# A change to a kernel

A Trainium2 kernel in raw Bass. Each change is traced through the code before it is run; then its result is given, and at the end why.

## The inputs

From the reference program:

~~~python
D_MODEL = 2048
BATCH = 1
SEQ = 256
DEPTH = 1
N_MIXERS = 3
PLE_DIM = 256
NORM_EPS = 1e-6
NEG_INF = -1e30
TINY = 1e-30
Q_BLOCK = 128
N_BUCKETS = 32
BUCKET_MAX_DIST = 2048
N_BIAS_HEADS = 16
LRU_WIDTH = D_MODEL
LRU_BLOCKS = 8
LRU_BLOCK_W = LRU_WIDTH // LRU_BLOCKS
CONV_W = 4
LRU_C = 8.0
DIL_PATTERNS = ((128, 1), (512, 4), (2048, 16))
N_DIL = len(DIL_PATTERNS)
DIL_HEADS = 16
DIL_HEAD_DIM = 64
DIL_WIDTH = DIL_HEADS * DIL_HEAD_DIM
DIL_IN_COLS = N_DIL * 3 * DIL_WIDTH + DIL_WIDTH
NSA_HEADS = 16
NSA_KV_GROUPS = 4
NSA_REP = NSA_HEADS // NSA_KV_GROUPS
NSA_HEAD_DIM = 128
NSA_WIDTH = NSA_HEADS * NSA_HEAD_DIM
NSA_KV_WIDTH = NSA_KV_GROUPS * NSA_HEAD_DIM
CMP_BLOCK = 32
CMP_STRIDE = 16
CMP_HIDDEN = 512
SEL_BLOCK = 64
SEL_TOPK = 16
WIN = 512
SEL_QCHUNK = 16
FORCE_BONUS = 1e4
NSA_SPLITS = (NSA_WIDTH,) + (NSA_KV_WIDTH,) * 6 + (3 * NSA_HEADS, NSA_WIDTH)
NSA_IN_COLS = sum(NSA_SPLITS)
CTX_LEN = 256
GRID_W = 64
D_CONV = D_MODEL // 2
CONV_WIDTH = 31
def setup_inputs(seed=0):
    out = dict(first_inputs(seed))
    for name, value in second_inputs(seed + 1).items():
        if name != "x":
            out[name + "_2"] = value
    return out
def setup_inputs(seed=0):
    import zlib
    import numpy as np
    out = dict(_drawn_inputs(seed))
    spreads = {}
    factors = {'a_b_r': 23.717,
     'a_b_i': 8.0,
     'ctx_2': 8.0,
     'c_ctx_2': 8.0,
     'b_mod_2': 2.765,
     'norm_pre_mix_2': 4.624,
     'norm_post_mix_2': 6.061,
     'norm_pre_mlp_2': 5.13,
     'norm_post_mlp_2': 6.042,
     'conv_dw_b_2': 42.97,
     'conv_ln_g_2': 52.377,
     'conv_ln_b_2': 200.0,
     'hgrn_lb_logits_2': 8.0,
     'hgrn_norm_g_2': 7.763}
    for name, (base, spread) in spreads.items():
        noise = np.random.default_rng([zlib.crc32(name.encode()), seed]).standard_normal(out[name].shape)
        drawn = base * np.exp(spread * noise) if base else spread * noise
        out[name] = jnp.asarray(drawn.astype(out[name].dtype))
    for name, factor in factors.items():
        out[name] = (out[name] * factor).astype(out[name].dtype)
    return out
~~~

## The kernel

This version passes the check below. Parts that the changes do not touch are left out, as marked.

~~~python
from contextlib import ExitStack
import numpy as np
import concourse.bass as bass
from concourse import mybir
F32 = mybir.dt.float32
FR = mybir.dt.float32r
U8 = mybir.dt.uint8
ALU = mybir.AluOpType
ACT = mybir.ActivationFunctionType
AX_X = mybir.AxisListType.X
P = 128
T = 256
D = 2048
KT = D // P
BLK = 1024
NF = 7
NB = 4
LA = 3
GBANKS = 4
KB = 256
PARAMS = [
    ("norm_pre", 16), ("norm_post", 16), ("conv_w", 64), ("conv_b", 16), ("b_r", 16), ("b_i", 16),
    ("lam", 16), ("c", 16), ("cc", 16), ("b_mod", 96), ("npm", 16), ("nqm", 16), ("npl", 16),
    ("nql", 16), ("dw_w", 31 * 8), ("dw_b", 8), ("ln_g", 8), ("ln_b", 8), ("lb", 32), ("hng", 8),
]
PCOL = {}
_at = 0
for _n, _w in PARAMS:
    PCOL[_n] = _at
    _at += _w
NPARAM = _at
NCONST = 128 + 4
STAT = {n: i + 1 for i, n in enumerate(
    ["x", "y1", "x2", "ctx", "cmean", "cvar", "ro0", "ro1", "ro2", "ro3", "y2", "x3", "out"])}
RECIP = {n: i + 1 for i, n in enumerate(n for n in STAT if n != "cmean")}
NORMED = {"ux": 0, "um": 1, "uc": 2, "u2": 3}
SQUARES = {"aout": 0, "pleg": 1, "wout": 2, "mlp2": 3}
PARTS_OF = {"small_params": 6, "recurrence": 16, "prepare_ctx": 26, "conv_branch": 46, "conv_split": 8,
            "ctx_decayed": 8, "ctx_states": 18, "hgrn": 27, "readout": 7}
HALVES = ("mlp1", "mlp2")
AFTER = {"xb": 3, "gate": 2, "pleg": 1, "cg": 1, "ff": 1, "fb": 1, "gc": 1, "gh": 2, "mlp1": 2}
def timetable():
    blocks, order, steps = [], [], []
    mods = [i for i in range(192) if i // 8 not in (0, 1, 2, 3, 20)]
    spread = [i for i in range(192) if i // 8 in (0, 2, 3)]
    paused = [False]
    def add(kind, name, index, los=(0, BLK), arg=None):
        order.append((kind, index if arg is None else arg))
        for lo in los:
            blocks.append({"of": "w", "name": name, "index": index, "lo": lo})
    def add_mod(n, until):
        for _ in range(n):
            if mods and mods[0] % 8 == 0 and not paused[0] and mods[0] > 64:
                paused[0] = True
                return
            paused[0] = False
            if mods and mods[0] < until:
                blocks.append({"of": "v", "name": "mod", "index": mods.pop(0), "lo": 0})
    def add_spread():
        if spread:
            i = spread.pop(0)
            blocks.append({"of": "p", "name": "mod", "index": i, "lo": 0, "fill": False, "first": i % 8 == 0,
                           "last": i % 8 == 7})
    def add_quad(kind, name, one, fill=(0, 0, 0), after=0):
        order.append((kind, tuple(range(one, one + 4))))
        cg, kp0, kp1 = fill
        ring = [{"of": "w", "name": name, "index": one + b // 2, "lo": b % 2 * BLK} for b in range(8)]
        ring[after:after] = [{"of": "p", "name": "mod", "index": 8 * cg + kp, "lo": 0, "fill": True,
                              "first": kp == kp0, "last": kp == kp1 - 1} for kp in range(kp0, kp1)]
        blocks.extend(ring)
# ... lines 71 to 118 left out
    for q in range(4):
# ... lines 120 to 123 left out
        for j in range(16):
            add("mlp2", "mlp2", 4 * j + q, arg=(q, j))
            add_mod(1, 192)
    assert not mods and not spread
# ... lines 128 to 136 left out
    rows, chains, background, beside, calls, finished = [], [], [], [], {}, set()
    def next_bank():
        g = st["bank"] % GBANKS
        st["bank"] += 1
        uses[g] += 1
        return g, uses[g]
    def close():
        cg = st["open"]
        st["open"] = None
        n = 2 if cg < 8 else 1
        for v in range(n):
            closes.append((cg, v, *next_bank()))
        steps.append(("close", cg))
    def end_row():
        while rows:
            row_step()
    def row_step():
        cg, n, last = rows[0]
        rows[0][1] += 1
        if n == 0:
            rows_at.append((cg, last, any(r[0] == cg for r in rows_at)))
        if n != 1:
            steps.append(("row", len(rows_at) - 1, {0: 0, 2: 1, 3: 2}[n]))
        if n == 3:
            rows.pop(0)
# ... lines 162 to 180 left out
    def mods_done(lo, hi):
        if st["open"] is not None and lo <= st["open"] < hi:
            close()
        if any(lo <= r[0] < hi for r in rows):
            end_row()
    def load_ahead():
        while st["issued"] < min(st["ready"] + NF, len(blocks)):
            steps.append(("load", st["issued"]))
            st["issued"] += 1
    def low_parts():
        steps.extend(st["low"])
        st["low"] = []
# ... lines 193 to 212 left out
    def step():
        for line in (background, beside):
            while line:
# ... lines 216 to 225 left out
                line.pop(0)
    def finish():
        while background or beside:
            step()
    def advance():
        for c in list(chains):
            c[2] += 1
            if 2 <= c[2] <= AFTER[c[0]] + 1:
                steps.append(("after", c[0], c[1], c[2] - 1))
            if c[2] == AFTER[c[0]] + 1:
                chains.remove(c)
    def settle():
        while chains:
            advance()
    def begin(ahead=LA):
        prepare(ahead=ahead)
        advance()
        if rows and st["used"] >= st["hold"]:
            row_step()
        skip()
    def skip():
        while blocks[st["at"]]["of"] != "w":
            st["at"] += 1
    def end():
        used_at.append(st["prod"])
        st["at"] += 1
        st["used"] += 1
    def tick(n=1):
        st["since"] += n
        if st["since"] >= st["stride"]:
            st["since"] = 0
            step()
    def product(what, n, first=True, last=True):
        at = len(steps)
        for k in range(n):
            kind, j, h = what
            off = k * 512 + j % 4 * P if kind == "plep" else (j[2] * 2 + k) * T + j[3] * P if kind == "gates" else k * P
            steps.append(("prod", (kind, j), 8 * h + k, off, first and k == 0, last and k == n - 1, k == n - 1,
                          st["used"]))
            if k + 1 < n:
                tick()
        st["prod"] += 1
        return at
    def new_tile(what):
        tile[what] = list(next_bank())
    def evac(what):
        tile[what].append(st["prod"])
        steps.append(("evac", what))
        if what[0] in AFTER:
            chains.append([what[0], what[1], 0])
    def linear(kind, j, halves=2):
        new_tile((kind, j))
        for h in range(halves):
            begin()
            product((kind, j, h), 8, first=h == 0, last=h == halves - 1)
            end()
            tick()
        evac((kind, j))
# ... lines 284 to 287 left out
        def make(until):
            nonlocal made
            while made < min(until, KT):
                steps.append(("make", kind, made))
                made += 1
# ... lines 293 to 327 left out
    for kind, j in order:
# ... lines 329 to 423 left out
        elif kind in ("pw", "hout"):
# ... lines 425 to 427 left out
        elif kind in ("gc", "gh"):
# ... lines 429 to 437 left out
        elif kind == "mlp1":
            if quad:
                steps.append(("stat", "y2"))
                prepare(fill=3)
                for k in range(4):
# ... lines 443 to 447 left out
                steps.append(("gains", "mlp"))
                steps.append(("recip", "x3"))
                linear_quad(kind, j)
            else:
                linear(kind, j)
        elif kind == "mlp2":
            if j == (3, 0):
                mods_done(20, 24)
                steps.append(("gains", "out"))
            linear(kind, j)
    steps.append(("stat", "out"))
    steps.append(("finish",))
    return {"steps": steps, "blocks": blocks, "tile": tile, "used": used_at, "closes": closes, "rows": rows_at}
class Once:
    def __init__(self, engine):
        self.engine, self.passed = engine, {}
    def wait_ge(self, sem, value):
        if self.passed.get(sem, 0) < value:
            self.passed[sem] = value
            self.engine.wait_ge(sem, value)
def program(nc, ins, out):
    with ExitStack() as ctx:
        build(nc, ctx, ins, out)
def build(nc, ctx, ins, out):
    plan = timetable()
    steps, blocks, tile, used = plan["steps"], plan["blocks"], plan["tile"], plan["used"]
    closes, rows = plan["closes"], plan["rows"]
    def sb(name, shape, dt):
        return ctx.enter_context(nc.sbuf_tensor(name, shape, dt))
    def sem(name):
        return ctx.enter_context(nc.semaphore(name))
    WF = sb("WF", [P, NF, BLK], F32)
    WH = sb("WH", [P, NB, BLK], FR)
    WL = sb("WL", [P, NB, BLK], FR)
    SR = sb("SR", [P, 64 * KB], FR)
    PR = sb("PR", [P, NPARAM], F32)
    CN = sb("CN", [P, NCONST], F32)
    MK = sb("MK", [P, 7, P], U8)
    ONES = sb("ONES", [P, P], F32)
    MOD = sb("MOD", [P, 96], F32)
    MODC = sb("MODC", [P, 32], F32)
    SM = sb("SM", [P, 384], F32)
    AR = sb("AR", [P, 89 * KB], F32)
    bank = [ctx.enter_context(nc.psum_tensor(f"bank{i}", [P, 512], F32)) for i in range(8)]
    DR = nc.dram_tensor("x_kept", (P, KT * T), F32, kind="Internal").ap()
    landed = [sem(f"landed{i}") for i in range(NF)]
    s_gain, s_par, s_mk, s_p, s_c, s_keep, s_back, s_out = (
        sem(n) for n in ("s_gain", "s_par", "s_mk", "s_p", "s_c", "s_keep", "s_back", "s_out"))
    s_x = [sem(f"s_x{q}") for q in range(4)]
    w_hi, w_lo, prod, mod_v, mod_p = (sem(n) for n in ("w_hi", "w_lo", "prod", "mod_v", "mod_p"))
    free = [sem(f"free{g}") for g in range(GBANKS)]
    close_t, row_a, row_t, row_v = (sem(n) for n in ("close_t", "row_a", "row_t", "row_v"))
    st_mm, st_sq, st_rs = (sem(n) for n in ("st_mm", "st_sq", "st_rs"))
    n_t, n_hi, n_lo = (sem(n) for n in ("n_t", "n_hi", "n_lo"))
    sq, acc = sem("sq"), sem("acc")
    ones_ok, c_sig, cf_ok, x_sq, x_part, mk_ok = (
        sem(n) for n in ("ones_ok", "c_sig", "cf_ok", "x_sq", "x_part", "mk_ok"))
    sp_v, sp_a, sp_ok = (sem(n) for n in ("sp_v", "sp_a", "sp_ok"))
    cv_a, xc_v, xc_hi, xc_lo = (sem(n) for n in ("cv_a", "xc_v", "xc_hi", "xc_lo"))
    dec, rc_v, rc_s, h_done = (sem(n) for n in ("dec", "rc_v", "rc_s", "h_done"))
    ga, gz, ys_hi, ys_lo = (sem(n) for n in ("ga", "gz", "ys_hi", "ys_lo"))
    ps_hi, ps_lo, ds_x, ds_hi, ds_lo, x2 = (sem(n) for n in ("ps_hi", "ps_lo", "ds_x", "ds_hi", "ds_lo", "x2"))
    cx_a, cx_v, cb_v, cb_a, co_ok, cs_hi, cs_lo, k_ok = (
        sem(n) for n in ("cx_a", "cx_v", "cb_v", "cb_a", "co_ok", "cs_hi", "cs_lo", "k_ok"))
    ctx_t, ctx_a, ctx_s, ctx_c = (sem(n) for n in ("ctx_t", "ctx_a", "ctx_s", "ctx_c"))
    hg_k, hg_vt, hg_va, hg_dg, hg_sd, hg_xk, hg_pt, hg_kv, hg_lv, hg_sp, hg_of, hg_so, hg_qq, hg_ot, hg_o = (
        sem(n) for n in ("hg_k", "hg_vt", "hg_va", "hg_dg", "hg_sd", "hg_xk", "hg_pt", "hg_kv", "hg_lv", "hg_sp", "hg_of",
                         "hg_so", "hg_qq", "hg_ot", "hg_o"))
    ro_a, ro_v, oh_hi, oh_lo = (sem(n) for n in ("ro_a", "ro_v", "oh_hi", "oh_lo"))
    sg_a, sg_v, gated_v = sem("sg_a"), sem("sg_v"), sem("gated_v")
    ys2_v, ys2_hi, ys2_lo = (sem(n) for n in ("ys2_v", "ys2_hi", "ys2_lo"))
    x3_v, x3_sq, mid_v, mid_hi, mid_lo = (sem(n) for n in ("x3_v", "x3_sq", "mid_v", "mid_hi", "mid_lo"))
    mid_c, y2_a, y2_s, out_v = (sem(n) for n in ("mid_c", "y2_a", "y2_s", "out_v"))
    v_own, a_own, p_own = sem("v_own"), sem("a_own"), sem("p_own")
    def area(at, tiles, t=T):
        a = AR[:, int(at * KB):int(at * KB) + tiles * t]
        return a.rearrange("p (k t) -> p k t", t=t)
    def split_area(at, tiles):
        a = SR[:, int(at * KB):int(at * KB) + 2 * tiles * T]
        return a.rearrange("p (k h t) -> p k h t", h=2, t=T)
    def raw(ap):
        return ap.bitcast(F32)
    def par(name, i=0, n=1):
        return PR[:, PCOL[name] + i:PCOL[name] + i + n]
    tiny = [0]
    def small(n):
        tiny[0] += n
        assert tiny[0] <= 384
        return SM[:, tiny[0] - n:tiny[0]]
    def rs_b(rs, w):
        return bass.AP(tensor=rs.tensor, offset=rs.offset, ap=[rs.ap[0], [0, w], [1, T]])
    def flat(X):
        return X.rearrange("p k t -> p (k t)")
    def blocks_of(X, m):
        return X.rearrange("p (n two m) -> p n two m", two=2, m=m)
    def totals(Tt):
        return Tt.rearrange("p (n two) -> p n two", two=2)
    def spread(Tt, which, m):
        v = totals(Tt)[:, :, which]
        return bass.AP(tensor=v.tensor, offset=v.offset, ap=[v.ap[0], v.ap[1], [0, m]])
    def turned(X):
        return bass.AP(tensor=X.tensor, offset=X.offset + T - 1, ap=[X.ap[0], [-1, T]])
    def alternating(X, quad0, m, head):
        ap = [[2 * m, 64 // m], [512 + m, 2]]
        if m > 1:
            ap.append([1, m])
        return bass.AP(tensor=X.tensor, offset=X.offset + head * T + quad0 * P, ap=[X.ap[0]] + ap)
    ident, eps, zero_c = CN[:, 0:128], CN[:, 128:129], CN[:, 129:130]
    zeros = bass.AP(tensor=zero_c.tensor, offset=zero_c.offset, ap=[zero_c.ap[0], [0, T]])
    XT, CT, PT, BIG = area(0, 16), area(24, 16), area(56, 2), area(64, 16)
    MF = flat(area(64, 4))[:, 0:7 * P].rearrange("p (l t) -> p l t", t=P)
    MA = [AR[:, 87 * KB:89 * KB], AR[:, 62 * KB:64 * KB]]
    RW = AR[0:2, 80 * KB:82 * KB]
    SQ = [area(82, 1)[:, 0, :], area(83, 1)[:, 0, :]]
    ACC = area(84, 1)[:, 0, :]
    RSTD = [area(85, 1)[:, 0, :], area(86, 1)[:, 0, :]]
    RX = RC = RSTD[1]
    XPARTS = area(82, 4)
    UX, UC, UM, DS, PS = split_area(0, 16), split_area(32, 16), split_area(0, 16), split_area(0, 16), split_area(28, 2)
    XCf, XCs, XB = area(32, 8), split_area(32, 8), area(58, 4)
    RR, II, AA, T2 = area(40, 4), area(44, 4), area(48, 4), area(52, 4)
    H, GT, YS = area(16, 16), area(58, 4), split_area(32, 16)
    YO, PP = area(32, 16), area(64, 16)
# ... lines 571 to 573 left out
    CV, CO = area(66, 8), area(74, 8)
    KFc, KBc, WFc, WBc = area(66, 8), area(74, 8), area(32, 8), area(48, 8)
    CS, OH = split_area(32, 8), split_area(48, 8)
    Y1, YH, YS2, YO1, XT2 = area(66, 16), area(0, 16), split_area(32, 16), area(16, 16), area(32, 16)
    MID, YO2, MT, SQB = split_area(32, 16), area(48, 16), area(64, 4), area(0, 16)
    CXQ = area(48, 16)
    TK = [AR[:, 50 * KB:53 * KB], AR[:, 53 * KB:56 * KB]]
    KK, QQ, KD = AR[:, 40 * KB:44 * KB], AR[:, 44 * KB:48 * KB], AR[:, 48 * KB:50 * KB]
    SS, TT = AR[:, 50 * KB:54 * KB], AR[:, 54 * KB:58 * KB]
    XK = [AR[:, 84 * KB:86 * KB], KD]
# ... lines 584 to 597 left out
    def bank_of(what):
        return bank[tile[what][0]]
    def psum(what):
        return bank_of(what)[:, 0:T]
    def cross(what):
        return bank_of(what)[:, T:2 * T]
    def left(what):
        g, n, _ = tile[what]
        return free[g], n
    def full(what):
        return prod, tile[what][2]
    def sg_done(n):
        return sg_v, n + 1
    def freed(i):
        b = blocks[i]
        return {"w": w_lo, "v": mod_v, "p": mod_p}[b["of"]], b["n"]
    def mod_blocks(cg):
        return max(b["n"] for b in blocks if b["of"] == "v" and b["index"] // 8 == cg)
    def row_bank(n):
        return (6, 4)[n % 2]
    def close_of(cg):
        return [(n, c) for n, c in enumerate(closes) if c[0] == cg]
    def idle(name):
        def parts(_):
            for _ in range(PARTS_OF[name]):
                yield
        return parts
    ST = {"x": (RX, T, D), "y1": (RSTD[0], T, D), "x2": (RSTD[0], T, D), "ctx": (RC, T, D), "cvar": (SQ[1], T, 1024),
          "y2": (RSTD[0], T, D), "x3": (RSTD[1], T, D), "out": (RSTD[0], T, D)}
    for _pr in range(4):
        ST[f"ro{_pr}"] = (flat(Vx[:, 2 * _pr:2 * _pr + 2, :]), 512, P)
    NORM = {
        "um": (UX, XT, gsc, lambda k: MOD[:, k:k + 1], RSTD[0], area(42, 3), "x2"),
        "uc": (UC, CT, gscc, lambda k: MODC[:, k:k + 1], RC, area(45, 3), "ctx"),
        "u2": (UM, XT2, gsf, lambda k: MOD[:, 48 + k:49 + k], RSTD[1], area(68, 3), "x3"),
    }
    MAKES = {"cv": "um", "mlp1": "u2"}
    def sync_program(sync):
        w = Once(sync)
        xv = ins["xT"].rearrange("p (k t) -> p k t", t=T)
        ov = out.rearrange("p (k t) -> p k t", t=T)
        for what, *a in steps:
            if what == "start":
                n = PCOL["norm_pre"] + 16
                sync.dma_start(PR[:, 0:n], ins["params"][:, 0:n]).then_inc(s_gain, 16)
            elif what == "load_x":
                q = a[0]
                sync.dma_start(XT[:, 4 * q:4 * q + 4, :], xv[:, 4 * q:4 * q + 4, :]).then_inc(s_x[q], 16)
            elif what == "load_params":
                n = PCOL["norm_pre"] + 16
                sync.dma_start(PR[:, n:], ins["params"][:, n:]).then_inc(s_par, 16)
                sync.dma_start(CN[:, :], ins["consts"]).then_inc(s_par, 16)
            elif what == "load":
                i = a[0]
                b = blocks[i]
                if i >= NF:
                    w.wait_ge(*freed(i - NF))
                sync.dma_start(WF[:, i % NF, :], ins[b["name"]][b["index"]][:, b["lo"]:b["lo"] + BLK]).then_inc(
                    landed[i % NF], 16)
            elif what == "load_late":
                w.wait_ge(st_rs, RECIP["x"])
                sync.dma_start(MF, ins["masks"]).then_inc(s_mk, 16)
                w.wait_ge(n_lo, 16)
                sync.dma_start(PT, ins["pT"].rearrange("p (k t) -> p k t", t=T)).then_inc(s_p, 16)
            elif what == "load_ctx":
                w.wait_ge(ys_lo, 16)
                w.wait_ge(ds_lo, 8)
                sync.dma_start(CT, ins["ctxT"].rearrange("p (k t) -> p k t", t=T)).then_inc(s_c, 16)
            elif what == "keep":
                w.wait_ge(x2, 16)
                sync.dma_start(DR.rearrange("p (k t) -> p k t", t=T), XT).then_inc(s_keep, 16)
            elif what == "back":
                w.wait_ge(oh_lo, 8)
                w.wait_ge(s_keep, 16)
                sync.dma_start(XT2, DR.rearrange("p (k t) -> p k t", t=T)).then_inc(s_back, 16)
            elif what == "finish":
                at = 0
                for n, k in enumerate((4, 4, 4, 3, 1)):
                    w.wait_ge(out_v, n + 1)
                    sync.dma_start(ov[:, at:at + k, :], YO2[:, at:at + k, :]).then_inc(s_out, 16)
                    at += k
                sync.wait_ge(s_out, 80)
    def tensor_program(tensor):
        w = Once(tensor)
        def mm(o, l, r, start, stop):
            return tensor.matmul(o, l, r, start=start, stop=stop, skip_group_check=True)
        moving = {"xb": UX, "gate": UX, "aout": YS, "plep": PS, "pleg": DS, "cv": UX, "cg": UX, "i": UX, "ff": UX,
                  "fb": UX, "q": UX, "g": UX, "pw": CS, "gc": UX, "hout": OH, "gh": UX, "wout": YS2, "mlp1": UM,
                  "mlp2": MID}
        def both(X):
            return bass.AP(tensor=X.tensor, offset=X.offset, ap=[X.ap[0], [32 * KB, 2], [1, T]])
        def product(what, kt, off, start, stop, inc, n):
            kind, j = what
            slot = n % NB
            if kind != "gates":
                hi, lo = moving[kind][:, kt, 0, :], moving[kind][:, kt, 1, :]
            o = psum((kind, j))
            w.wait_ge(w_lo, n + 1)
            if start:
                g, uses, _ = tile[(kind, j)]
                w.wait_ge(free[g], uses - 1)
            if kind in ("xb", "gate"):
                w.wait_ge(n_lo, kt + 1)
            elif kind in ("cv", "cg", "q", "g", "gc", "gh"):
                w.wait_ge(n_lo, 16 + kt + 1)
            elif kind in ("i", "ff", "fb"):
                w.wait_ge(n_lo, 32 + kt + 1)
                o, hi, lo = bank_of((kind, j))[:, :], both(hi), both(lo)
            elif kind == "mlp1":
# ... lines 707 to 722 left out
            elif kind == "wout":
                w.wait_ge(ys2_lo, kt + 1)
            elif kind == "mlp2":
                w.wait_ge(mid_lo, 16 * j[0] + kt + 1)
            wh, wl = WH[:, slot, off:off + P], WL[:, slot, off:off + P]
# ... lines 728 to 734 left out
            if inc:
                last.then_inc(prod, 1)
        def stat(name):
            n = STAT[name]
            w.wait_ge(st_sq, n - 1)
            if name == "x":
                w.wait_ge(ones_ok, 1)
# ... lines 742 to 761 left out
        def x3_part(k):
            w.wait_ge(st_sq, STAT["y2"])
            w.wait_ge(x3_sq, k + 1)
            for n in range(4):
                i = mm(bank[7][:, 0:T], ONES[:, :], SQB[:, 4 * k + n, :], k + n == 0, k == 3 and n == 3)
            if k == 3:
                i.then_inc(st_mm, 1)
        def mod_product(i):
            b = blocks[i]
            kp = b["index"] % 8
            if b["first"]:
                w.wait_ge(row_a, b["rows"] - 1)
                w.wait_ge(cf_ok, 1)
            w.wait_ge(landed[i % NF], 16 * (i // NF + 1))
# ... lines 776 to 781 left out
        def row(n):
            w.wait_ge(s_par, 32)
            w.wait_ge(row_a, n + 1)
            w.wait_ge(row_v, n)
            for x in range(4):
                i = tensor.transpose(bank[5][:, 2 * x:2 * x + 2], RW[:, x * P:x * P + P], ident[0:2, 0:2])
            i.then_inc(row_t, 1)
        def close(cg):
            for n, (_, v, g, uses) in close_of(cg):
                w.wait_ge(s_par, 32)
                w.wait_ge(free[g], uses - 1)
                w.wait_ge(mod_v, mod_blocks(cg))
                for x in range(4):
                    i = tensor.transpose(bank[g][:, x * P:x * P + P], MA[v][:, x * P:x * P + P], ident)
                i.then_inc(close_t, 1)
        def prepare_ctx(_):
            for _ in range(9):
                yield
            stat("ctx")
            for _ in range(17):
                yield
        def conv_branch(_):
            for _ in range(39):
                yield
            stat("cmean")
            for _ in range(4):
                yield
            stat("cvar")
            for _ in range(3):
                yield
        def ctx_states(_):
            yield
            yield
            for h in range(8):
                w.wait_ge(k_ok, 2)
                w.wait_ge(row_v, len(rows) - 1)
                w.wait_ge(ctx_a, h)
                for st in range(2):
# ... lines 820 to 893 left out
        def readout(pr):
            for _ in range(3):
                yield
            stat(f"ro{pr}")
            for _ in range(4):
                yield
# ... lines 900 to 919 left out
    def scalar_program(scalar):
        w = Once(scalar)
        own = [0]
        def act(o, x, f, scale=1.0, bias=0.0):
            if f == ACT.Copy:
                return scalar.activation(o, x, f, scale=scale)
            return scalar.activation(o, x, f, scale=scale, bias=bias)
        def mark(i):
            i.then_inc(a_own, 1)
            own[0] += 1
            return own[0]
        def high(i, k):
            w.wait_ge(landed[i % NF], 16 * (i // NF + 1))
            if k >= NB:
                w.wait_ge(prod, used[k - NB])
            act(WH[:, k % NB, :], WF[:, i % NF, :], ACT.Copy).then_inc(w_hi, 1)
        def root(name):
            dst, cols, n = ST[name]
            w.wait_ge(st_mm, STAT[name])
            w.wait_ge(s_par, 32)
            act(dst, bank[7][:, 0:cols], ACT.Sqrt, scale=1.0 / n, bias=eps).then_inc(st_sq, 1)
        def normed(name, k):
            S, _, _, sh, _, tmp, _ = NORM[name]
            w.wait_ge(n_t, 16 * (NORMED[name] - 1) + k + 1)
            act(S[:, k, 0, :], tmp[:, k % 3, :], ACT.Identity, bias=sh(k)).then_inc(n_hi, 1)
# ... lines 945 to 963 left out
        def square(group, ft, src):
            if ft == 0:
                w.wait_ge(st_sq, {0: STAT["x"], 1: STAT["y1"], 2: STAT["ro3"], 3: STAT["y2"]}[group])
                if group == 2:
                    w.wait_ge(hg_pt, 28)
# ... lines 969 to 977 left out
        def evac(what):
# ... lines 979 to 982 left out
            if kind == "xb":
                w.wait_ge(s_par, 32)
                w.wait_ge(*left(what))
                w.wait_ge(xc_lo, j - 7)
                w.wait_ge(h_done, 4 * (j // 4 - 1))
# ... lines 988 to 995 left out
            elif kind == "gate":
                w.wait_ge(*left(what))
                w.wait_ge(xc_v, 16)
                w.wait_ge(ys_lo, j - 1)
# ... lines 1000 to 1025 left out
            elif kind == "i":
                if j == 0:
                    w.wait_ge(st_sq, STAT["ctx"])
                    w.wait_ge(s_keep, 16)
                    w.wait_ge(n_lo, 48)
                act(Vx[:, j, :], bank_of(what)[:, 0:T], ACT.Copy)
                act(Vc[:, j, :], bank_of(what)[:, T:2 * T], ACT.Copy).then_inc(leave, 1)
            elif kind in ("ff", "fb"):
                X, C = (Fx, Fc) if kind == "ff" else (Bx, Bc)
# ... lines 1035 to 1051 left out
            elif kind == "mlp1":
                if j < 2:
                    w.wait_ge(hg_ot, 8)
                w.wait_ge(mid_lo, j - 1)
                act(MT[:, j % 2, :], cross(what), ACT.Copy).then_inc(mid_c, 1)
            elif kind == "mlp2":
                q, t = j
                y = YO2[:, t, :]
                if q == 0:
                    act(y, ps, ACT.Copy).then_inc(y2_a, 1)
                if q == 3:
                    w.wait_ge(*left(what))
                    square(3, t, y)
                    w.wait_ge(gated_v, 3)
                    i = act(y, y, ACT.Copy, scale=ggf[:, t:t + 1])
                    if t == 15:
                        i.then_inc(y2_s, 1)
        def after(kind, j, n):
            if kind == "xb" and n == 2:
# ... lines 1071 to 1085 left out
            elif kind == "mlp1" and n == 1:
                w.wait_ge(mid_v, j + 1)
                if j % 16 == 0:
                    w.wait_ge(*full(("mlp2", (j // 16 - 1, 15)) if j else ("wout", 15)))
                act(MID[:, j % 16, 0, :], MT[:, 2 + j % 2, :], ACT.Copy).then_inc(mid_hi, 1)
        def row(n):
            w.wait_ge(mod_p, rows[n][1])
            w.wait_ge(row_t, n)
            if n == len(rows) - 1:
                w.wait_ge(ys2_lo, 16)
            elif n == len(rows) - 2:
                w.wait_ge(x2, 16)
            act(RW, bank[row_bank(n)][0:2, :], ACT.Copy).then_inc(row_a, 1)
        def small_params(_):
            w.wait_ge(sp_v, 1)
            act(el, al, ACT.Exp, scale=-1.0).then_inc(sp_a, 1)
            for _ in range(4):
                yield
            w.wait_ge(sp_v, 2)
            act(le, le, ACT.Exp).then_inc(sp_a, 1)
            yield
            yield
        def recurrence(g):
            yield
            for k in range(4):
                ft = 4 * g + k
                w.wait_ge(sp_ok, 1)
                w.wait_ge(*left(("gates", (g, k // 2, 0, k % 2))))
                w.wait_ge(h_done, 4 * g)
                e = mark(act(AA[:, k, :], RR[:, k, :], ACT.Exp, scale=nsp[:, ft:ft + 1]))
# ... lines 1116 to 1141 left out
        def conv_branch(_):
            for _ in range(39):
                yield
            w.wait_ge(st_mm, STAT["cmean"])
            act(SQ[1], bank[7][:, 0:T], ACT.Copy, scale=1.0 / 1024).then_inc(st_sq, 1)
            yield
            w.wait_ge(cb_v, 2)
# ... lines 1149 to 1157 left out
        def conv_split(_):
            for _ in range(4):
                yield
            w.wait_ge(co_ok, 1)
            w.wait_ge(*full(("fb", 7)))
            for t in range(8):
                act(CS[:, t, 0, :], CO[:, t, :], ACT.Copy).then_inc(cs_hi, 1)
                if t % 2:
                    yield
# ... lines 1167 to 1223 left out
            for h in range(2 * pr, 2 * pr + 2):
                act(OH[:, h, 0, :], Qx[:, h, :], ACT.Copy).then_inc(oh_hi, 1)
            yield
        running = {}
        for what, *a in steps:
            if what == "high":
                high(*a)
            elif what == "evac":
                evac(a[0])
            elif what == "after":
                after(*a)
            elif what == "make":
                make(*a)
            elif what == "bg":
                name = a[0]
                if a[1] == 1:
                    running[name] = {
                        "small_params": small_params, "recurrence": recurrence, "prepare_ctx": prepare_ctx,
                        "conv_branch": conv_branch, "conv_split": conv_split, "ctx_states": ctx_states, "hgrn": hgrn,
                        "readout": readout}.get(name[0], idle(name[0]))(name[1])
                next(running[name], None)
            elif what == "row" and a[1] == 0:
                row(a[0])
            elif what == "warm":
                act(warm[:, a[0]:a[0] + 1], eps, ACT.Sqrt)
            elif what in ("stat", "recip"):
                root(a[0])
            elif what == "add_y2":
                k = a[0]
                w.wait_ge(x3_v, k + 1)
                w.wait_ge(ys2_lo, 16)
                act(SQB[:, 4 * k:4 * k + 4, :], XT2[:, 4 * k:4 * k + 4, :], ACT.Square).then_inc(x3_sq, 1)
            elif what == "split_p":
                w.wait_ge(s_p, 16)
                w.wait_ge(*full(("gate", 15)))
                for k in range(2):
                    act(PS[:, k, 0, :], PT[:, k, :], ACT.Copy).then_inc(ps_hi, 1)
            elif what == "start":
                w.wait_ge(ones_ok, 1)
                act(warm[:, 0:1], ONES[:, 0:1], ACT.Sqrt)
            elif what == "x_square":
                q = a[0]
                w.wait_ge(s_x[q], 16)
                act(BIG[:, 4 * q:4 * q + 4, :], XT[:, 4 * q:4 * q + 4, :], ACT.Square).then_inc(x_sq, 1)
            elif what == "conditions":
                w.wait_ge(s_par, 32)
                act(cs, PR[:, PCOL["c"]:PCOL["c"] + 32], ACT.Sigmoid).then_inc(c_sig, 1)
    def vector_program(vector):
        w = Once(vector)
        own = [0]
        added, gained, summed = {}, {}, {}
        def tt(o, a, b, op):
            return vector.tensor_tensor(o, a, b, op)
        def ts(o, a, s1, s2, op1, op2=None):
            return vector.tensor_scalar(o, a, s1, s2, op1, op2) if op2 is not None else vector.tensor_scalar(
                o, a, s1, s2, op1)
        def stt(o, a, s, b, op1, op2):
            return vector.scalar_tensor_tensor(o, a, s, b, op1, op2)
        def mark(i):
            i.then_inc(v_own, 1)
            own[0] += 1
            return own[0]
        def marked():
            w.wait_ge(v_own, own[0])
        def low_part(i, k):
            w.wait_ge(w_hi, k + 1)
            tt(WL[:, k % NB, :], WF[:, i % NF, :], raw(WH[:, k % NB, :]), ALU.subtract).then_inc(w_lo, 1)
# ... lines 1291 to 1313 left out
        def close(cg):
            for n, (_, v, g, uses) in close_of(cg):
                w.wait_ge(close_t, n + 1)
                dst = (MOD if v == 0 else MODC)[:, 4 * cg:4 * cg + 4]
                vector.tensor_reduce(dst, bank[g][:, :].rearrange("p (x k) -> p x k", k=P), AX_X, ALU.add).then_inc(
                    free[g], 1)
                w.wait_ge(free[g], uses)
                added[cg] = mark(tt(dst, dst, par("b_mod", 4 * cg, 4), ALU.add))
        def row(n):
            cg, _, more = rows[n]
            w.wait_ge(row_t, n + 1)
            if more:
                w.wait_ge(row_v, n)
            cols = bank[5][:, 0:8].rearrange("p (x v) -> p x v", v=2)
            for v in range(2 if cg < 8 else 1):
                dst = (MOD if v == 0 else MODC)[:, 4 * cg:4 * cg + 4]
                i = tt(dst, cols[:, :, v], dst if more else par("b_mod", 4 * cg, 4), ALU.add)
            i.then_inc(row_v, 1)
        def mods_in(lo, hi):
            w.wait_ge(row_v, max((n + 1 for n, r in enumerate(rows) if lo <= r[0] < hi), default=0))
            w.wait_ge(v_own, max((at for cg, at in added.items() if lo <= cg < hi), default=0))
        def gains(which):
            if which == "mix":
                mods_in(0, 8)
                gained["um"] = v_own, mark(stt(gsc, MOD[:, 16:32], 1.0, par("npm", 0, 16), ALU.add, ALU.mult))
            elif which == "wout":
                mods_in(8, 12)
                tt(gga, MOD[:, 32:48], par("nqm", 0, 16), ALU.mult).then_inc(gated_v, 1)
            elif which == "mlp":
                mods_in(12, 20)
                stt(gsf, MOD[:, 64:80], 1.0, par("npl", 0, 16), ALU.add, ALU.mult).then_inc(gated_v, 1)
                gained["u2"] = gated_v, 2
            else:
                mods_in(20, 24)
                tt(ggf, MOD[:, 80:96], par("nql", 0, 16), ALU.mult).then_inc(gated_v, 1)
        def inverse(name):
            dst = ST[name][0]
            w.wait_ge(st_sq, STAT[name])
            vector.reciprocal(dst, dst).then_inc(st_rs, 1)
        def normed(name, k):
            S, X, gain, sh, rs, tmp, stat = NORM[name]
            at = 16 * NORMED[name]
            def low(k):
                t = tmp[:, k % 3, :]
                w.wait_ge(n_hi, at + k + 1)
                stt(S[:, k, 1, :], t, sh(k), raw(S[:, k, 0, :]), ALU.add, ALU.subtract).then_inc(n_lo, 1)
            w.wait_ge(st_rs, RECIP[stat])
            if name in gained:
                w.wait_ge(*gained[name])
            if name == "um":
                w.wait_ge(x2, 16)
            elif name == "u2":
                w.wait_ge(x3_v, 4)
            w.wait_ge(n_lo, at + k - 2)
            stt(tmp[:, k % 3, :], X[:, k, :], gain[:, k:k + 1], rs, ALU.mult, ALU.mult).then_inc(n_t, 1)
            if k:
# ... lines 1370 to 1372 left out
        def make(kind, k):
# ... lines 1374 to 1380 left out
            elif k % 2 == 0:
                w.wait_ge(st_rs, RECIP["y1"])
                w.wait_ge(*left(("aout", 15)))
                mark(tt(YO[:, k:k + 2, :], YO[:, k:k + 2, :], rs_b(RSTD[0], 2), ALU.mult))
                marked()
# ... lines 1386 to 1388 left out
        def evac(what):
            kind, j = what
            ps, leave = psum(what), left(what)[0]
            if kind == "xb":
                w.wait_ge(*full(what))
                w.wait_ge(st_rs, RECIP["x"])
                w.wait_ge(cv_a, j - 3)
                w.wait_ge(xc_v, j - 3)
# ... lines 1397 to 1407 left out
            elif kind == "mlp2":
# ... lines 1409 to 1411 left out
                if q == 0:
                    w.wait_ge(y2_a, t + 1)
                else:
                    w.wait_ge(*left(("mlp2", (q - 1, t))))
                    mark(tt(y, y, ps, ALU.add))
                    marked()
                tt(y, y, cross(what), ALU.add).then_inc(leave, 1)
        def after(kind, j, n):
            if kind == "xb" and n == 1:
                x, xc = XB[:, j % 4, :], XCf[:, j % 8, :]
                w.wait_ge(cv_a, j + 1)
                w.wait_ge(*left((kind, j)))
                for tap in (2, 1, 0):
                    s = 3 - tap
# ... lines 1426 to 1435 left out
            elif kind == "gate" and n == 1:
                w.wait_ge(ga, j + 1)
                w.wait_ge(h_done, j + 1)
                w.wait_ge(*left((kind, j)))
                mark(tt(GT[:, j % 2, :], GT[:, j % 2, :], H[:, j, :], ALU.mult))
                marked()
# ... lines 1442 to 1445 left out
            elif kind == "pleg":
                s = area(58 + j % 4, 1)[:, 0, :]
                w.wait_ge(*left((kind, j)))
                mark(tt(s, s, PP[:, j, :], ALU.mult))
                marked()
                w.wait_ge(ds_x, 8)
                tt(XT[:, j, :], XT[:, j, :], s, ALU.add).then_inc(x2, 1)
            elif kind == "cg":
                w.wait_ge(*left((kind, j)))
                tt(CV[:, j, :], CV[:, j, :], SQ[j % 2], ALU.mult).then_inc(sg_v, 1)
            elif kind in ("ff", "fb"):
                d = j + (8 if kind == "fb" else 0)
                w.wait_ge(*left((kind, j)))
                for X in ((Fx, Fc) if kind == "ff" else (Bx, Bc)):
                    mark(ts(X[:, j, :], X[:, j, :], oml[:, d:d + 1], lb[:, d:d + 1], ALU.mult, ALU.add))
            elif kind == "gc":
                w.wait_ge(*left((kind, j)))
                tt(Y1[:, j, :], Y1[:, j, :], SQ[j % 2], ALU.mult).then_inc(sg_v, 1)
            elif kind == "gh" and n == 1:
                w.wait_ge(*left((kind, j)))
                mark(tt(YH[:, j, :], YH[:, j, :], SQ[j % 2], ALU.mult))
                marked()
# ... lines 1468 to 1472 left out
            elif kind == "mlp1" and n == 1:
                h = MT[:, j % 2, :]
                w.wait_ge(mid_c, j + 1)
                tt(h, psum((kind, j)), h, ALU.add).then_inc(left((kind, j))[0], 1)
                w.wait_ge(*left((kind, j)))
                stt(MT[:, 2 + j % 2, :], h, 0.0, h, ALU.max, ALU.mult).then_inc(mid_v, 1)
            elif kind == "mlp1":
# ... lines 1480 to 1527 left out
        def recurrence(g):
            def inputs(k):
                w.wait_ge(dec, 4 * g + k + 1)
                tt(II[:, k, :], II[:, k, :], XCf[:, 4 * (g % 2) + k, :], ALU.mult)
                return stt(RR[:, k, :], T2[:, k, :], 1.0, RR[:, k, :], ALU.add, ALU.mult)
# ... lines 1533 to 1543 left out
            for k in range(4):
# ... lines 1545 to 1547 left out
                marked()
                vector.tensor_tensor_scan(H[:, ft, :], AA[:, k, :], II[:, k, :], 0.0, ALU.mult, ALU.add).then_inc(
                    h_done, 1)
                yield
# ... lines 1552 to 1573 left out
        def conv_branch(_):
# ... lines 1575 to 1593 left out
            w.wait_ge(acc, 28)
            vector.tensor_reduce(SQ[0], CO.rearrange("p k t -> p t k"), AX_X, ALU.add).then_inc(cb_v, 1)
            yield
            yield
            yield
            yield
            w.wait_ge(st_sq, STAT["cmean"])
            tt(CO, CO, rs_b(SQ[1], 8), ALU.subtract).then_inc(cb_v, 1)
            w.wait_ge(cb_a, 1)
            vector.tensor_reduce(SQ[0], CV.rearrange("p k t -> p t k"), AX_X, ALU.add).then_inc(cb_v, 1)
            yield
            yield
            yield
            inverse("cvar")
            yield
            w.wait_ge(st_rs, RECIP["cvar"])
            mark(tt(CO, CO, rs_b(SQ[1], 8), ALU.mult))
            marked()
# ... lines 1612 to 1618 left out
        def conv_split(_):
            for _ in range(4):
                yield
            for t in range(8):
                w.wait_ge(cs_hi, t + 1)
                tt(CS[:, t, 1, :], CO[:, t, :], raw(CS[:, t, 0, :]), ALU.subtract).then_inc(cs_lo, 1)
                if t % 2:
                    yield
# ... lines 1627 to 1644 left out
        def hgrn(pr):
            h0 = 2 * pr
            q, f, b = (flat(X[:, h0:h0 + 2, :]) for X in (Qx, Fx, Bx))
            w.wait_ge(*left(("q", h0 + 1)))
            w.wait_ge(ctx_c, 8)
            w.wait_ge(hg_o, pr)
# ... lines 1651 to 1659 left out
            for level in range(7):
                m = 1 << level
                mk = MK[:, level, :]
                mkb = bass.AP(tensor=mk.tensor, offset=mk.offset, ap=[mk.ap[0], [0, 4], [1, P]])
                nf, nb = TT[:, at:at + 256 // m], TT[:, at + 256 // m:at + 512 // m]
                at += 512 // m
                yield
                if level == 0:
# ... lines 1668 to 1686 left out
                else:
                    w.wait_ge(hg_sp, 7 * pr + level)
                vector.copy_predicated(
                    SSv, mkb.rearrange("p (a b) x -> p a b x", a=2),
                    bank[5 - level % 2][:, :].rearrange("p (a b x) -> p a b x", a=2, b=2)).then_inc(hg_sp, 1)
# ... lines 1692 to 1702 left out
        def readout(pr):
            h0 = 2 * pr
            rs, ov = flat(Vx[:, h0:h0 + 2, :]), flat(Qx[:, h0:h0 + 2, :])
            for _ in range(4):
                yield
            inverse(f"ro{pr}")
            yield
            yield
            w.wait_ge(st_rs, RECIP[f"ro{pr}"])
            for h in range(2):
                c = slice(h * T, h * T + T)
                i = stt(ov[:, c], ov[:, c], par("hng", h0 + h), rs[:, c], ALU.mult, ALU.mult)
            mark(i)
            marked()
            w.wait_ge(*left(("g", h0 + 1)))
            tt(ov, ov, flat(Gx[:, h0:h0 + 2, :]), ALU.mult).then_inc(ro_v, 1)
            for h in range(h0, h0 + 2):
                w.wait_ge(oh_hi, h + 1)
                tt(OH[:, h, 1, :], Qx[:, h, :], raw(OH[:, h, 0, :]), ALU.subtract).then_inc(oh_lo, 1)
            yield
        running = {}
        for what, *a in steps:
            if what == "low":
                low_part(*a)
            elif what == "modv":
                mod_sum(a[0])
            elif what == "evac":
                evac(a[0])
            elif what == "after":
                after(*a)
            elif what == "make":
                make(*a)
            elif what == "bg":
                name = a[0]
                if a[1] == 1:
                    running[name] = {
                        "small_params": small_params, "recurrence": recurrence, "prepare_ctx": prepare_ctx,
                        "conv_branch": conv_branch, "conv_split": conv_split, "ctx_decayed": ctx_decayed, "hgrn": hgrn,
                        "readout": readout}.get(name[0], idle(name[0]))(name[1])
                next(running[name], None)
            elif what == "close":
                close(a[0])
            elif what == "row" and a[1] == 2:
                row(a[0])
            elif what == "gains":
                gains(a[0])
            elif what in ("stat", "recip"):
                inverse(a[0])
            elif what == "add_y2":
                k = 4 * a[0]
                w.wait_ge(st_rs, RECIP["y2"])
                w.wait_ge(*left(("wout", 15)))
                w.wait_ge(s_back, 16)
                mark(tt(YO1[:, k:k + 4, :], YO1[:, k:k + 4, :], rs_b(RSTD[0], 4), ALU.mult))
                marked()
                tt(XT2[:, k:k + 4, :], XT2[:, k:k + 4, :], YO1[:, k:k + 4, :], ALU.add).then_inc(x3_v, 1)
            elif what == "split_p":
                for k in range(2):
                    w.wait_ge(ps_hi, k + 1)
                    tt(PS[:, k, 1, :], PT[:, k, :], raw(PS[:, k, 0, :]), ALU.subtract).then_inc(ps_lo, 1)
            elif what == "masks":
                w.wait_ge(s_mk, 16)
                vector.tensor_copy(MK[:, :, :], MF).then_inc(mk_ok, 1)
            elif what == "conditions":
                w.wait_ge(c_sig, 1)
                tt(cf, cs, PR[:, PCOL["c"]:PCOL["c"] + 32], ALU.mult).then_inc(cf_ok, 1)
            elif what == "finish":
                at = 0
                w.wait_ge(st_rs, RECIP["out"])
                w.wait_ge(y2_s, 1)
                for k in (4, 4, 4, 3, 1):
                    y = YO2[:, at:at + k, :]
                    mark(tt(y, y, rs_b(RSTD[0], k), ALU.mult))
                    marked()
                    tt(y, y, XT2[:, at:at + k, :], ALU.add).then_inc(out_v, 1)
                    at += k
    def pool_program(pool):
        w = Once(pool)
        pool.memset(ONES[:, :], 1.0).then_inc(ones_ok, 1)
        for q in range(4):
            s = BIG[:, 4 * q:4 * q + 2, :]
            w.wait_ge(x_sq, q + 1)
            pool.tensor_tensor(s, s, BIG[:, 4 * q + 2:4 * q + 4, :], ALU.add).then_inc(p_own, 1)
            w.wait_ge(p_own, q + 1)
            pool.tensor_tensor(XPARTS[:, q, :], s[:, 0, :], s[:, 1, :], ALU.add).then_inc(x_part, 1)
        for group in range(4):
            for ft in range(1, 15):
                w.wait_ge(sq, 16 * group + ft + 1)
                w.wait_ge(acc, 14 * group + ft - 1)
                pool.tensor_tensor(ACC, ACC, SQ[ft % 2], ALU.add).then_inc(acc, 1)
    blk = ctx.enter_context(nc.Block())
    blk.sync(sync_program)
    blk.tensor(tensor_program)
    blk.scalar(scalar_program)
    blk.vector(vector_program)
    blk.gpsimd(pool_program)
def masks():
    s = np.arange(P)[:, None]
    t = np.arange(P)[None, :]
    return np.stack([((s // (2 << l) == t // (2 << l)) & (s // (1 << l) != t // (1 << l))).astype(np.float32)
                     for l in range(7)], axis=1)
def kernel(**inputs):
    import concourse.bacc as _bacc
    from concourse.bass_utils import run_bass_kernel_spmd as _run
    a = {k: np.asarray(v) for k, v in inputs.items()}
    def feat(x):
        return x.reshape(-1, P).T
    def tokens(x):
        return np.ascontiguousarray(x.T.reshape(-1, P, T).transpose(1, 0, 2).reshape(P, -1))
    def tiles(w, cols):
        k, n = w.shape
        return np.ascontiguousarray(
            w.reshape(k // P, P, n // cols, cols).transpose(2, 1, 0, 3).reshape(n // cols, P, -1))
    def beside(w, one):
        four = w[one:one + 4].reshape(4, P, 4, 2, 2, P).transpose(2, 1, 3, 4, 0, 5).reshape(4, P, 2048)
        return np.concatenate([w[:one], four, w[one + 4:]])
    vec = {
        "norm_pre": a["norm_pre"][0], "norm_post": a["norm_post"][0], "conv_w": a["a_conv_w"][0].reshape(-1),
# ... lines 1821 to 1831 left out
    arrays = {
# ... lines 1833 to 1846 left out
        "mlp1": beside(tiles(a["mlp_w1_2"][0], P), 0),
        "mlp2": np.ascontiguousarray(
            a["mlp_w2_2"][0].reshape(4, 16, P, 16, P).transpose(3, 0, 2, 1, 4).reshape(64, P, 2048)),
    }
    nc = _bacc.Bacc("TRN2", target_bir_lowering=False, num_devices=1, dynamic_dma_scratch_size=1024)
    args = {}
    for n, v in arrays.items():
        args[n] = nc.dram_tensor(f"in_{n}", v.shape, mybir.dt.from_np(v.dtype), kind="ExternalInput").ap()
    out = nc.dram_tensor("out_0", (P, KT * T), F32, kind="ExternalOutput").ap()
# ... lines 1856 to 1860 left out
~~~

## The check

Each version is built for the chip and then run in the instruction-level simulator with its race detector on. The run must end, and the outputs must be finite and agree with the reference within bounds. A version can fail by a data race, a semaphore race, a deadlock, NaN or inf, wrong values, a read of memory that it has not written, or a refusal by the build. The simulator fills memory that was never written with NaN and refuses most reads of bytes that still belong to an earlier tile.

## Change 1, to the kernel above

~~~diff
--- before.py
+++ after.py
@@ -39,6 +39,7 @@
             "ctx_decayed": 8, "ctx_states": 18, "hgrn": 27, "readout": 7}
 HALVES = ("mlp1", "mlp2")
 AFTER = {"xb": 3, "gate": 2, "pleg": 1, "cg": 1, "ff": 1, "fb": 1, "gc": 1, "gh": 2, "mlp1": 2}
+LAST = [(0, "v"), (2, "v"), (10, "p"), (4, "v"), (12, "p"), (6, "v"), (14, "p"), (8, "v")]
 def timetable():
     blocks, order, steps = [], [], []
     mods = [i for i in range(192) if i // 8 not in (0, 1, 2, 3, 20)]
@@ -517,7 +518,8 @@
     sg_a, sg_v, gated_v = sem("sg_a"), sem("sg_v"), sem("gated_v")
     ys2_v, ys2_hi, ys2_lo = (sem(n) for n in ("ys2_v", "ys2_hi", "ys2_lo"))
     x3_v, x3_sq, mid_v, mid_hi, mid_lo = (sem(n) for n in ("x3_v", "x3_sq", "mid_v", "mid_hi", "mid_lo"))
-    mid_c, y2_a, y2_s, out_v = (sem(n) for n in ("mid_c", "y2_a", "y2_s", "out_v"))
+    mid_c, y2_a, y2_s, out_v, out_p, r_out, z_out = (
+        sem(n) for n in ("mid_c", "y2_a", "y2_s", "out_v", "out_p", "r_out", "z_out"))
     v_own, a_own, p_own = sem("v_own"), sem("a_own"), sem("p_own")
     def area(at, tiles, t=T):
         a = AR[:, int(at * KB):int(at * KB) + tiles * t]
@@ -671,12 +673,11 @@
                 w.wait_ge(s_keep, 16)
                 sync.dma_start(XT2, DR.rearrange("p (k t) -> p k t", t=T)).then_inc(s_back, 16)
             elif what == "finish":
-                at = 0
-                for n, k in enumerate((4, 4, 4, 3, 1)):
-                    w.wait_ge(out_v, n + 1)
-                    sync.dma_start(ov[:, at:at + k, :], YO2[:, at:at + k, :]).then_inc(s_out, 16)
-                    at += k
-                sync.wait_ge(s_out, 80)
+                for n, (at, by) in enumerate(LAST):
+                    w.wait_ge(*((out_v, 1 + sum(b == "v" for _, b in LAST[:n])) if by == "v" else
+                                (out_p, 1 + sum(b == "p" for _, b in LAST[:n]))))
+                    sync.dma_start(ov[:, at:at + 2, :], YO2[:, at:at + 2, :]).then_inc(s_out, 16)
+                sync.wait_ge(s_out, 16 * len(LAST))
     def tensor_program(tensor):
         w = Once(tensor)
         def mm(o, l, r, start, stop):
@@ -1248,6 +1249,9 @@
                 act(warm[:, a[0]:a[0] + 1], eps, ACT.Sqrt)
             elif what in ("stat", "recip"):
                 root(a[0])
+            elif what == "finish":
+                w.wait_ge(r_out, 1)
+                act(RSTD[1], bank[4][:, 0:T], ACT.Copy).then_inc(r_out, 1)
             elif what == "add_y2":
                 k = a[0]
                 w.wait_ge(x3_v, k + 1)
@@ -1746,7 +1750,7 @@
                 row(a[0])
             elif what == "gains":
                 gains(a[0])
-            elif what in ("stat", "recip"):
+            elif what in ("stat", "recip") and a[0] != "out":
                 inverse(a[0])
             elif what == "add_y2":
                 k = 4 * a[0]
@@ -1767,15 +1771,20 @@
                 w.wait_ge(c_sig, 1)
                 tt(cf, cs, PR[:, PCOL["c"]:PCOL["c"] + 32], ALU.mult).then_inc(cf_ok, 1)
             elif what == "finish":
-                at = 0
-                w.wait_ge(st_rs, RECIP["out"])
+                r = bank[4][:, 0:T]
+                w.wait_ge(st_sq, STAT["out"])
+                w.wait_ge(row_a, len(rows))
+                vector.reciprocal(r, RSTD[0]).then_inc(r_out, 1)
+                w.wait_ge(r_out, 1)
                 w.wait_ge(y2_s, 1)
-                for k in (4, 4, 4, 3, 1):
-                    y = YO2[:, at:at + k, :]
-                    mark(tt(y, y, rs_b(RSTD[0], k), ALU.mult))
-                    marked()
-                    tt(y, y, XT2[:, at:at + k, :], ALU.add).then_inc(out_v, 1)
-                    at += k
+                w.wait_ge(*left(("mlp2", (3, 15))))
+                for n, at in enumerate(at for at, by in LAST if by == "v"):
+                    z = bank[n % GBANKS].rearrange("p (k t) -> p k t", t=T)
+                    y = YO2[:, at:at + 2, :]
+                    w.wait_ge(out_v, n - GBANKS + 1)
+                    tt(z, y, rs_b(r, 2), ALU.mult).then_inc(z_out, 1)
+                    w.wait_ge(z_out, n + 1)
+                    tt(y, z, XT2[:, at:at + 2, :], ALU.add).then_inc(out_v, 1)
     def pool_program(pool):
         w = Once(pool)
         pool.memset(ONES[:, :], 1.0).then_inc(ones_ok, 1)
@@ -1790,6 +1799,13 @@
                 w.wait_ge(sq, 16 * group + ft + 1)
                 w.wait_ge(acc, 14 * group + ft - 1)
                 pool.tensor_tensor(ACC, ACC, SQ[ft % 2], ALU.add).then_inc(acc, 1)
+        w.wait_ge(y2_s, 1)
+        w.wait_ge(r_out, 2)
+        for n, at in enumerate(at for at, by in LAST if by == "p"):
+            y = YO2[:, at:at + 2, :]
+            pool.tensor_tensor(y, y, rs_b(RSTD[1], 2), ALU.mult).then_inc(p_own, 1)
+            w.wait_ge(p_own, 4 + n + 1)
+            pool.tensor_tensor(y, y, XT2[:, at:at + 2, :], ALU.add).then_inc(out_p, 1)
     blk = ctx.enter_context(nc.Block())
     blk.sync(sync_program)
     blk.tensor(tensor_program)
~~~

### Trace

1. The hunks, in order.
   - `LAST` is new: five "v" pairs (0, 2, 4, 6, 8) and three "p" pairs (10, 12, 14).
   - New semaphores are `out_p`, `r_out` and `z_out`.
   - Sync "finish" issues eight stores of two tiles and then waits for `s_out` 128.
   - Scalar "finish" copies `bank[4][:, 0:T]` to `RSTD[1]` and increments `r_out`.
   - Vector skips `inverse("out")`.
   - Vector "finish" puts the reciprocal in bank 4, products in banks 0 to 3, and sums in `YO2`.
   - Pool gets a tail over three pairs, using `RSTD[1]`, `p_own` and `out_p`.

2. Coverage and store waits. The pairs start at 0, 2, 10, 4, 12, 6, 14, 8, so all 16 tiles are named once. The thresholds are `out_v` 1, `out_v` 2, `out_p` 1, `out_v` 3, `out_p` 2, `out_v` 4, `out_p` 3, `out_v` 5. Vector increments `out_v` five times and pool increments `out_p` three times. Each threshold covers the pair being stored, since both engines go through their pairs in `LAST` order. Eight DMAs give 8 * 16 = 128 = `16 * len(LAST)`. The stores touch disjoint tiles, and only the total is waited for.

3. Does dropping `inverse("out")` starve a wait? It removes the last `st_rs` increment. The printed wait for `RECIP["out"]` stood in vector's "finish" and is removed with it. `steps.append(("stat", "out"))` is followed only by "finish", so no later statistic needs that count. Scalar's `root("out")` still writes `RSTD[0]` and brings `st_sq` to 13, and vector waits `STAT["out"]` = 13. With `a[0] != "out"` false, the step falls through the chain and matches nothing.

4. Bank 4 before the reciprocal. `row_bank(n)` is `(6, 4)[n % 2]`, and scalar's `row` reads that bank with `then_inc(row_a, 1)`. Vector waits `row_a` at `len(rows)`, so every row copy has finished. The mod products behind those rows finished before them, through `mod_p`. The hgrn level products in bank 4 are read by vector in `copy_predicated`, and vector waits for that read's `hg_sp` at the next level. The reciprocal writes fp32 to PSUM from an SBUF source, which the Trainium skill's PSUM page allows. Vector then waits `r_out` 1 before reading it, so the value is complete.

5. Operands of the vector loop. `tt(z, y, rs_b(r, 2), ALU.mult)` has one SBUF input, one PSUM input and an fp32 PSUM output. `tt(y, z, XT2...)` also has a single PSUM input. `z` is [128, 2, 256], one whole bank of 512 fp32 values, and `rs_b` gives [128, 2, 256] with a zero step. `bank[n % GBANKS].rearrange` is called on the tensor itself, where other printed lines slice first; nothing printed rules that form out.

6. Slots of the vector loop. At n = 0 the wait is `out_v` -3, which `Once` skips; z is bank 0 and `z_out` reaches 1. At n = 2 it is bank 2, with `z_out` 3 before the sum. At n = 4 it is bank 0 again, after `out_v` >= 1, which the n = 0 sum supplies. The last matmul tile is covered by `left(("mlp2", (3, 15)))`. Earlier mlp2 tiles were emptied by vector's `tt(y, y, cross(what), ALU.add).then_inc(leave, 1)`, and scalar's q = 0 read of `ps` precedes `y2_a`, which vector waits for. Banks 0 to 3 hold.

7. Who else touches `YO2`? Scalar squares each tile and then scales it in place, and the t = 15 copy carries `y2_s`. Vector and pool both wait `y2_s` 1. Vector takes tiles 0 to 9 and pool takes 10 to 15, so their writes are disjoint.

8. Pool tail. `p_own` stands at 4 after the first loop. The three products raise it to 5, 6, 7, and the waits are 5, 6, 7. All operands are SBUF: `YO2`, `RSTD[1]`, `XT2`. `XT2` is final after vector's `x3_v` writes; pool reaches it through `r_out` 2, which scalar gives after vector's `r_out` 1, later in vector's order. `RSTD[1]` is area 86. Its x3 readers are vector's u2 products, earlier than the reciprocal, so scalar's overwrite comes after them.

9. `r_out` as a shared semaphore. Vector makes 0 to 1. Scalar's increment to 2 comes only after `w.wait_ge(r_out, 1)`, so the two increments are ordered, and value 1 can come only from vector. Pool's wait for 2 needs both. No cycle appears: vector waits for nothing that scalar does after the copy.

10. That last fact raises a question about bank 4: what separates scalar's read from vector's later reads of the same bank? Scalar runs `act(RSTD[1], bank[4][:, 0:T], ACT.Copy)` once `r_out` is 1. Vector passes `w.wait_ge(r_out, 1)` at the same value. Its next waits are `y2_s` 1 and `left(("mlp2", (3, 15)))`. The `y2_s` increment lies in scalar's evac of `(3, 15)`, before `root("out")`, which gave `st_sq` 13. So `y2_s` is already met, and so is the `left` count, since that evac waited for it.

11. Vector therefore starts `tt(z, y, rs_b(r, 2), ALU.mult)`, reading bank 4 columns 0 to 255 on all four quadrants, with nothing placing it after or before scalar's read of the same columns. Neither `z_out` nor `out_v` involves scalar. Vector never waits for `r_out` 2; only pool does. Both reads are released by one increment, so they are likely to overlap in time.

12. Are two reads harmless? For data dependence, yes. The skill's PSUM page, however, counts reads against reads: ScalarE and VectorE on one bank and quadrant together raise `PSUM_COLLISION`, and colliding readers mostly get wrong data. Reading the same bytes does not exempt them. Whether the race detector applies the bank rule to two reads is not shown by the code, which leaves a real chance of a pass.

13. Remaining points: parts of evac, square and stat are left out, and the finding does not rest on them. There is no new SBUF allocation. Values agree otherwise: y times the reciprocal root, plus `XT2`, as before.

14. Weighing. Counts, coverage, operands and PSUM reuse close. One fault stays open: the unordered ScalarE and VectorE accesses to bank 4 after `r_out` reaches 1, present on every schedule as a missing order. The forecast is a PSUM bank conflict, with the main doubt being the treatment of read against read.

Verdict before the run: it fails with a data race (chance of passing: 36 in 100).

### Result

The version failed with a data race.

~~~text
PsumBankConflict: PSUM bank conflict (core 0): DVE READ(bank4) and the earlier Activation READ(bank4) both use PSUM bank 4, partitions 0-31, and nothing orders them: the earlier instruction is Activation instruction #1463 and engine DVE is only synchronized with Activation instructions through #1462.
Prior Instruction I-20278 : ACT Activation wait:S[r_out]>=1 out=[dt.float32@AR_set+22016:[[22784, 128], [1, 256]]] in=[dt.float32@bank4_set:[[512, 128], [1, 256]], 0, 1, 0] func=ActivationFunctionType.Copy  update:S[r_out]++1
Current Instruction I-25073 : DVE TensorTensor wait:S[free2]>=100 out=[dt.float32@bank0_set:[[512, 128], [1, 512]]] in=[dt.float32@AR_set+12288:[[22784, 128], [1, 512]], dt.float32@bank4_set:[[512, 128], [0, 2], [1, 256]]] op=AluOpType.mult  update:S[z_out]++1
~~~

## Trying a fix

Steps 10 and 11 found this. Activation #1463 is the copy I-20278 into `RSTD[1]`; DVE product I-25073 reads bank 4 too, synchronized only through #1462. Vector's `w.wait_ge(r_out, 1)` counts its own increment alone, so the repair must make it count scalar's as well.

~~~diff
--- before.py
+++ after.py
@@ -1776,5 +1776,5 @@
                 w.wait_ge(row_a, len(rows))
                 vector.reciprocal(r, RSTD[0]).then_inc(r_out, 1)
-                w.wait_ge(r_out, 1)
+                w.wait_ge(r_out, 2)
                 w.wait_ge(y2_s, 1)
                 w.wait_ge(*left(("mlp2", (3, 15))))
~~~

Count 2 needs vector's reciprocal and then scalar's copy, so every product's read of bank 4 comes after the scalar read. Scalar waits only for count 1, so no cycle forms, and no later increment of `r_out` exists. Pool already waits for 2. The remaining risk is a second fault that the stop at the first product hid, in the reuse of banks 0 to 3, the pool tail or the stores; their printed counts close. Chance of passing: 88 in 100.

The patched version passed the check.

The pass confirms the missing order: once vector waits for `r_out` 2, no conflict or other fault is reported through the reuse of banks 0 to 3, the pool tail and the stores (the patched version was not run on a chip). It cures the fault and keeps the whole change. It gives up only the freedom of vector's first product to start before scalar's copy ends, and the bank rule forbids any overlap of the two.

## Why change 1 failed

The deciding rule is the bank rule of the Trainium skill's PSUM page: two engines on one bank and quadrant need an order between them, two reads included. On a chip an overlap raises `PSUM_COLLISION` and mostly returns wrong data to the readers, so harm is real when the reads coincide (not run). Before the change these lines needed no such order, because vector's "finish" read the reciprocal from `RSTD[0]` in SBUF.

The trace in hindsight. The forecast was right, by the right cause; steps 10 and 11 decided it, and they hold. The result settles step 12's doubt: the detector does report a read against a read. The patched version's pass also shows that the build accepts `bank[n % GBANKS].rearrange`, left open in step 5. Steps 6 and 7 leaned on evac, whose opening lines are left out; the finding needed none of them beyond the printed `y2_s` increment. The trace named no second fault, and the patched version showed none.

To carry over. When one engine's increment hands a PSUM bank to a second engine and the first goes on using the same bank and quadrant, look for something that orders the two uses, such as a wait on the second engine's completion, even if both only read.
